# A change to a kernel

A Trainium2 kernel in raw Bass for eight cores. Each change is traced through the code before it is run; then its result is given, and at the end why.

## The inputs

From the reference program:

~~~python
D_MODEL = 1024
BATCH = 32
SEQ = 2048
DEPTH = 1
MIX_WIDTH = D_MODEL
POOL_WIDTH = MIX_WIDTH // 2
POOL_WINDOWS = (2, 4, 8, 16)
POOL_GROUPS = len(POOL_WINDOWS)
POOL_CH = POOL_WIDTH // POOL_GROUPS
SGU_WIDTH = MIX_WIDTH - POOL_WIDTH
SGU_HEADS = 4
SGU_HD = SGU_WIDTH // SGU_HEADS
CHUNK = 128
IN_COLS = POOL_WIDTH + 2 * SGU_WIDTH
D_FF = int(math.ceil((8 * D_MODEL / 3) / 256) * 256)
LN_EPS = 1e-5
DEEPNORM_ALPHA = float((2.0 * DEPTH) ** 0.25)
DEEPNORM_BETA = float((8.0 * DEPTH) ** -0.25)
kernel_name = "hybrid_pool_sgu_deepnorm_layer"
def setup_inputs(seed: int = 0) -> dict:
    key = jax.random.key(seed)
    ks = jax.random.split(key, 16)
    f32 = jnp.float32
    def nrm(k, shape, scale):
        return jax.random.normal(k, shape, f32) * scale
    return {
        "x": jax.random.normal(ks[0], (BATCH, SEQ, D_MODEL), f32),
        "w_in": nrm(ks[1], (DEPTH, D_MODEL, IN_COLS), D_MODEL ** -0.5),
        "pool_w": nrm(ks[2], (DEPTH, POOL_GROUPS, POOL_CH, POOL_CH), POOL_CH ** -0.5),
        "pool_scale": 1.0 + nrm(ks[3], (DEPTH, POOL_WIDTH), 0.1),
        "sgu_ln_g": 1.0 + nrm(ks[4], (DEPTH, SGU_WIDTH), 0.01),
        "sgu_ln_b": nrm(ks[5], (DEPTH, SGU_WIDTH), 0.01),
        "sgu_w": nrm(ks[6], (DEPTH, SGU_HEADS, CHUNK, CHUNK), CHUNK ** -0.5),
        "sgu_b": 1.0 + nrm(ks[7], (DEPTH, SGU_HEADS, CHUNK), 0.01),
        "w_out": nrm(ks[8], (DEPTH, MIX_WIDTH, D_MODEL), MIX_WIDTH ** -0.5 * DEEPNORM_BETA),
        "ln1_g": 1.0 + nrm(ks[9], (DEPTH, D_MODEL), 0.01),
        "ln1_b": nrm(ks[10], (DEPTH, D_MODEL), 0.01),
        "w_gate_up": nrm(ks[11], (DEPTH, D_MODEL, 2 * D_FF), D_MODEL ** -0.5),
        "w_down": nrm(ks[12], (DEPTH, D_FF, D_MODEL), D_FF ** -0.5 * DEEPNORM_BETA),
        "ln2_g": 1.0 + nrm(ks[13], (DEPTH, D_MODEL), 0.01),
        "ln2_b": nrm(ks[14], (DEPTH, D_MODEL), 0.01),
    }
~~~

## The kernel

This version passes the check below. Parts that the changes do not touch are left out, as marked.

~~~python
import numpy as np
from contextlib import ExitStack
import concourse.bass as bass
import concourse.mybir as mybir
from concourse.bass_utils import run_bass_kernel_spmd
F32 = mybir.dt.float32
F16 = mybir.dt.float16
AF = mybir.ActivationFunctionType
ALU = mybir.AluOpType
N_CORES = 8
D = 1024
SEQ = 2048
TOK = 4 * SEQ
T = 1024
NT = TOK // T
DFF = 2816
NJ = DFF // 128
NH = NJ // 2
ALPHA = float(2.0 ** 0.25)
# ... lines 20 to 25 left out
    def wait_ge(self, sem, value):
        if self.seen.get(sem.name, 0) < value:
            self.seen[sem.name] = value
            self.engine.wait_ge(sem, value)
SEMAPHORES = (
# ... lines 31 to 38 stand in the diff
GATE_HEAD = ((1, 0), (2, 0), (1, 1), (1, 2), (2, 1), (6, 0), (6, 1), (5, 0), (7, 0), (3, 0), (4, 0), (2, 2),
             (5, 1), (7, 1), (6, 2), (3, 1), (4, 1))
GATE_STEP = ((1, 0), (5, 1), (2, 0), (7, 1), (6, 0), (3, 1), (4, 1))
GATE_UP = GATE_HEAD + tuple((p, c - d) for c in range(3, NJ + 1) for p, d in GATE_STEP if c - d < NJ)
GATE_UP_AT = {x: i + 1 for i, x in enumerate(GATE_UP)}
N_GU = len(GATE_UP)
# ... lines 45 to 48 left out
XB = (5, 6, 7, 4)
YB = (0, 1, 2, 3)
PLAIN_BANKS = (5, 6, 7, 4, 0, 1, 2, 3)
KPARTS = ((0, 4), (4, 8), (8, 11))
# ... lines 53 to 56 left out
GATE0 = (0, 4, 1, 5, 2, 6, 3, 7)
GATE0_BANK = (0, 1, 2, 3, 0, 1, 2, 3)
FOLD_BANK = (5, 6, 7, 4, 5, 6, 7, 4)
# ... lines 60 to 74 stand in the diff
    return 2 * t + i // 4 + 1 if t + 1 < NT else 2 * t + i + 1
def n_sq1(t, b):
    return 16 * t + b + 1 - (8 if t == NT - 1 else 0)
# ... lines 78 to 85 left out
def chunk_table():
# ... lines 87 to 89 left out
        at[key] = (slot, had[slot])
    for t in range(NT):
        if t == NT - 2:
# ... lines 93 to 99 stand in the diff
        if t + 1 < NT:
            for i in range(4):
                put(("out", t + 1, i), (4 + n + i) % 7)
# ... lines 103 to 107 left out
def build_nc():
    nc = bass.Bass("TRN2", target_bir_lowering=False)
    def din(name, shape):
        return nc.dram_tensor(name, list(shape), F32, kind="ExternalInput").ap()
# ... lines 112 to 130 left out
    w_dn_d = din("w_down", [NH, 128, 4, 512])
# ... lines 132 to 134 left out
    scr_dn = nc.dram_tensor("scr_dn", [7, 128, NH * 512], F16, kind="Internal").ap()
    scr_in = nc.dram_tensor("scr_in", [6, 128, 2048], F16, kind="Internal").ap()
    scr_out = nc.dram_tensor("scr_out", [4, 128, 2048], F16, kind="Internal").ap()
    with ExitStack() as es:
        def sb(name, shape, dt):
            return es.enter_context(nc.sbuf_tensor("sb_" + name, list(shape), dt))
        aR = sb("a", [128, 2 * NJ * 512], F16)
        hT = sb("hT", [128, 7 * 2048], F16)
        H = sb("h", [128, 12, D], F32)
        M = sb("mix", [128, 8, T], F16)
        XS = sb("xs", [128, 8192], F16)
        ring = sb("ring", [128, 7 * 2048], F16)
# ... lines 147 to 151 left out
        wsT = sb("wsT", [128, 4, 128], F16)
# ... lines 153 to 157 left out
        halo = sb("halo", [128, 4, 16], F16)
# ... lines 159 to 161 left out
        stv = sb("stv", [128, 8, 12], F32)
        junk = sb("junk", [128, D], F16)
        ps = es.enter_context(nc.psum_tensor("ps", [128, 8, 512], F32))
# ... lines 165 to 177 stand in the diff
            return region[:, byte_lo // 2: byte_lo // 2 + n]
        def rw(s, lo=0, hi=2048):
            return ring[:, s * 2048 + lo: s * 2048 + hi]
        def rk4(s):
            return rw(s).rearrange("p (k c) -> p k c", k=4)
        def rk8(s):
            return rw(s).rearrange("p (k c) -> p k c", k=8)
        def gblk(j, i, n=1):
            o = (j % 4) * 3584 + i * 512
            return ring[:, o: o + n * 512]
        Xh = [XS[:, half * 4096:(half + 1) * 4096].rearrange("p (k t) -> p k t", k=8) for half in range(2)]
        A_HALF = NJ * 1024
        A11, A12, A21, A22 = 0, NH * 1024, A_HALF, A_HALF + NH * 1024
        E1 = 16384
        XP_O, XP_W, Y_O = 12288, 1280, 8192
        U_O, Z_O = A_HALF + 14336, A_HALF + 6144
# ... lines 194 to 205 left out
        def hTv(n, k0=0, k1=4):
# ... lines 207 to 211 left out
        fold = hv(hT, 20480, 4096)
        sguw32, mask32 = fv(hT, 0, 512), fv(hT, 2048, 512)
        sb16, bs32, pw32, pw16 = hv(hT, 4096, 512), fv(hT, 5120, 512), fv(hT, 7168, 512), hv(hT, 9216, 512)
# ... lines 215 to 220 left out
        def tmp(t):
            r = M2 if t == NT - 1 else XS
            return ([fv(r, q * 2048, 512) for q in range(2)], [fv(r, 4096 + q * 2048, 512) for q in range(2)],
                    [fv(r, 8192 + q * 2048, 512) for q in range(2)], [hv(r, 12288 + q * 1024, 512) for q in range(2)],
                    [hv(r, 14336 + q * 1024, 512) for q in range(2)])
        TMP = [tmp(t) for t in range(NT)]
        def a1v(j):
# ... lines 228 to 238 stand in the diff
            w = Once(e)
            def group(bank, pairs, start=True, stop=True):
                n = len(pairs)
                for i, (lhsT, rhs) in enumerate(pairs):
                    ins = e.matmul(ps[:, bank, :], lhsT=lhsT, rhs=rhs, start=start and i == 0,
# ... lines 244 to 247 left out
            def in_weights(t, i):
# ... lines 249 to 253 left out
                else:
                    s, n = CHUNK[("in", t, i)]
                    w.wait_ge(t_chunk[s], 16 * n)
            def x_half(t, half):
                if t:
                    w.wait_ge(t_x[half], 16 * t)
# ... lines 260 to 265 left out
            def v_stage(t):
                sl = [rk4(in_slot(t, i)) for i in range(2)]
                def pairs(b, k0, k1):
# ... lines 269 to 317 left out
            def setup():
# ... lines 319 to 330 left out
                for i in range(8):
                    dh, g = i // 4, i % 4
                    bank = FOLD_BANK[i]
# ... lines 334 to 341 left out
            def gate(t, k, bank):
                half, h = k // 4, k % 4
# ... lines 344 to 349 left out
            def out_stage(t):
                w.wait_ge(S["dM"], 4 * t + 4)
                for i in range(16):
                    dh, b = out_at(t, i)
# ... lines 354 to 381 left out
            def product(t, name, j):
# ... lines 383 to 406 left out
                elif name == 2:
                    if j:
                        w.wait_ge(S["ds1"], NJ * t + j)
                    elif t + 1 == NT:
                        w.wait_ge(S["ddn"], n_dd(t - 1, 27))
# ... lines 412 to 419 left out
                elif name == 7:
                    if j:
                        w.wait_ge(S["da1"], NJ * t + j)
                    elif t + 1 == NT:
                        w.wait_ge(S["ddn"], n_dd(t - 1, 23))
# ... lines 425 to 428 left out
                bank = 4 if name == 2 else 3 if name in (7, 4) else j % 3
                wv = gblk(j, blk).rearrange("p (k f) -> p k f", k=4)
                h = h_side(side)
                group(bank, [(wv[:, k, :], h[:, k, :]) for k in range(4)], name in (1, 2, 7),
                      True).then_inc(S["pgu"], 1)
            def gate_up(t):
                k = 0
                for n, (name, j) in enumerate(GATE_UP):
                    product(t, name, j)
                    c = j if name in (1, 2, 6) else j + 1
                    if n >= len(GATE_HEAD) and name in (2, 3) and t + 1 < NT and k < 8:
                        bank = 5 + (7 - k) % 3
# ... lines 441 to 444 left out
                        gate(t + 1, k, bank)
                        k += 1
                    if c == NJ and t:
                        down(t, n - (N_GU - 4))
# ... lines 449 to 478 stand in the diff
                k0, k1 = KPARTS[n // 4] if n < 12 else (0, NH)
                base = t - 1
                bank = (XB if phase in (0, 2, 4, 6) else YB)[i]
                for c in range(k0 // 4, (k1 + 3) // 4):
                    s, had = CHUNK[("dn", t, 3 * phase + c)]
                    w.wait_ge(t_chunk[s], 16 * had)
                if phase == 0:
                    src = hv(aR, A11, NH * 512)
                    w.wait_ge(S["dm1"], NJ * t + k1)
                    if k0 == 0 and i < 3:
                        w.wait_ge(S["dg1"], 8 * min(t + 2, NT))
                    elif k0 == 0:
                        w.wait_ge(S["ds1"], NJ * (t + 1))
                elif phase == 1:
                    src = hv(aR, A12, NH * 512)
                    w.wait_ge(S["dm1"], NJ * (t + 1))
                    w.wait_ge(S["al2"], NJ * (t + 1))
                    w.wait_ge(S["da1"], NJ * (t + 1))
                elif phase == 2:
                    src = hv(aR, A11, NH * 512)
                    w.wait_ge(S["das"], 24 * base + 18)
                    w.wait_ge(S["ddn"], n_dd(t, i))
                elif phase == 3:
                    src = hv(aR, A21, NH * 512)
                    if t + 2 == NT:
                        w.wait_ge(S["do"], 16 * (t + 1) + 13 + i)
                    else:
                        w.wait_ge(S["ddn"], n_dd(t, 4 + i))
                elif phase == 4:
                    src = hv(hT, E1, NH * 512)
                    w.wait_ge(S["ddn"], n_dd(t, 8 + i))
                elif phase == 5:
                    src = hv(aR, A22, NH * 512)
                    w.wait_ge(S["dm2"], NJ * (t + 1))
                    w.wait_ge(S["ddn"], n_dd(t, 12 + i))
                else:
                    src = hv(aR, A12, NH * 512)
                    w.wait_ge(S["das"], 24 * base + 24)
                    w.wait_ge(S["ddn"], n_dd(t, 16 + i))
                pairs = []
# ... lines 519 to 522 left out
                if k1 == NH:
                    ins.then_inc(S["pdn"], 1)
# ... lines 525 to 545 left out
        def act_program(e):
            w = Once(e)
            def gelu_v(t, b):
# ... lines 549 to 554 stand in the diff
            def copy_p(t, q):
                g, half = q // 2, q % 2
                w.wait_ge(S["pp"], 8 * t + q + 1)
                e.activation(out=xp[:, g, 16 + half * 512:16 + half * 512 + 512], in_=ps[:, q, :],
                             func=AF.Copy).then_inc(S["ap"], 1)
            def gelu_u(t, q, bank):
                c, half = q // 2, q % 2
                w.wait_ge(S["pu"], 8 * t + q + 1)
                e.activation(out=uv[:, c, half * 512:half * 512 + 512], in_=ps[:, bank, :],
# ... lines 564 to 576 left out
            def normalise(t, b):
                r = row1(t, b)
                w.wait_ge(S["qc1"], 2 * t + b // 4 + 1)
# ... lines 580 to 585 left out
            def copy1(t, j):
                w.wait_ge(S["pgu"], n_gu(t, 1, j))
                if j == 0:
                    w.wait_ge(S["pu"], 8 * min(t + 2, NT))
                e.activation(out=TMP[t][0][j % 2], in_=ps[:, j % 3, :], func=AF.Copy).then_inc(S["as1"], 1)
            def copy2(t, j):
                w.wait_ge(S["pgu"], n_gu(t, 6, j))
                if t or j > 1:
                    w.wait_ge(S["da1"], NJ * t + j - 1)
                e.activation(out=TMP[t][1][j % 2], in_=ps[:, j % 3, :], func=AF.Copy).then_inc(S["as2"], 1)
            def copy4(t, j):
                w.wait_ge(S["pgu"], n_gu(t, 5, j))
                if t or j > 1:
                    w.wait_ge(S["da2"], NJ * t + j - 1)
                e.activation(out=TMP[t][2][j % 2], in_=ps[:, j % 3, :], func=AF.Copy).then_inc(S["as4"], 1)
# ... lines 601 to 686 left out
        def dve_program(e):
            w = Once(e)
            def tt(out, in0, in1, op):
                return e.tensor_tensor(out=out, in0=in0, in1=in1, op=op)
# ... lines 691 to 706 left out
            def v_normal(t, b):
                w.wait_ge(S["qv2"], 4 * t + b // 2 + 1)
                e.tensor_scalar(out=zv[:, b, :], in0=gv[b % 4], scalar1=stv[:, b, 6:7], scalar2=stv[:, b, 9:10],
                                op0=ALU.subtract, op1=ALU.mult).then_inc(S["dzv"], 1)
            def pool_scan(t, g):
                odd, win = t % 2, WINDOWS[g]
                w.wait_ge(S["ap"], 8 * t + 2 * g + 2)
                w.wait_ge(S["qpad"], 4 * t + g + 1)
                w.wait_ge(S["dM"], 4 * t + g)
                if odd:
                    w.wait_ge(S["dyl"], 4 * (t // 2) + g + 1)
                e.tensor_tensor_scan(out=yv, data0=xp[:, g, 16:1040], data1=xp[:, g, 16 - win:1040 - win],
                                     initial=ylast[:, g:g + 1] if odd else 0.0, op0=ALU.add,
                                     op1=ALU.subtract).then_inc(S["dsc"], 1)
                w.wait_ge(S["dsc"], 4 * t + g + 1)
                if not odd:
                    e.tensor_copy(out=ylast[:, g:g + 1], in_=yv[:, T - 1:T]).then_inc(S["dyl"], 1)
                    w.wait_ge(S["tcw"], 16)
                    tt(yv[:, 0:16], yv[:, 0:16], cw[:, g, :], ALU.mult).then_inc(S["dcw"], 1)
            def pool_mix(t, g):
                if t % 2 == 0:
                    w.wait_ge(S["dcw"], 4 * (t // 2) + g + 1)
                e.scalar_tensor_tensor(out=M[:, g, :], in0=xp[:, g, 16:1040], scalar=-float(WINDOWS[g]), in1=yv,
                                       op0=ALU.mult, op1=ALU.add).then_inc(S["dM"], 1)
            def gate(t, k, bank):
                half, h = (k // 4, k % 4) if t else (GATE0[k] // 4, GATE0[k] % 4)
# ... lines 733 to 735 left out
                e.scalar_tensor_tensor(out=mixh(h, half).rearrange("p (q t) -> p q t", q=4),
                                       in0=ps[:, bank, :].rearrange("p (q t) -> p q t", q=4), scalar=sgT[:, h:h + 1],
                                       in1=Bsg[:, h:h + 1, :].broadcast_to([128, 4, 128]), op0=ALU.mult,
                                       op1=ALU.add).then_inc(S["dg1"], 1)
                w.wait_ge(S["dg1"], 8 * t + k + 1)
                w.wait_ge(S["au"], 8 * t + 2 * h + half + 1)
                tt(mixh(h, half), mixh(h, half), uv[:, h, half * 512:half * 512 + 512],
                   ALU.mult).then_inc(S["dg2"], 1)
            def mean1(t, b):
                r = row1(t, b)
                w.wait_ge(S["do"], 16 * t + (8 + b if t == NT - 1 else 8 * (b // 4) + b % 4 + 4) + 1)
                e.tensor_scalar(out=col(r, 2), in0=col(r, 0), scalar1=col(r, 1), scalar2=-1.0 / D, op0=ALU.add,
                                op1=ALU.mult).then_inc(S["dnm1"], 1)
# ... lines 749 to 755 stand in the diff
                    w.wait_ge(S["ddn"], n_dd(t, 24 + b))
                e.tensor_scalar(out=col(16 + b, 2), in0=col(16 + b, 0), scalar1=col(16 + b, 1), scalar2=-1.0 / D,
                                op0=ALU.add, op1=ALU.mult).then_inc(S["dnm2"], 1)
            def gain1(t, b):
# ... lines 760 to 762 left out
                e.scalar_tensor_tensor(out=hb, in0=hb, scalar=col(r, 2), in1=g1B[:], op0=ALU.add,
                                       op1=ALU.mult).then_inc(S["dx1"], 1)
            def shift1(t, b):
                hb, r = hrow(t, b), row1(t, b)
                w.wait_ge(S["tnorm"], 16 * 4)
                w.wait_ge(S["dx1"], 8 * t + b + 1)
                e.scalar_tensor_tensor(out=hb, in0=hb, scalar=col(r, 5), in1=b1B[:], op0=ALU.mult,
                                       op1=ALU.add).then_inc(S["dy1"], 1)
            def gain2(t, i):
# ... lines 772 to 775 left out
                e.scalar_tensor_tensor(out=hb, in0=hb, scalar=col(16 + b, 2), in1=g2B[:], op0=ALU.add,
                                       op1=ALU.mult).then_inc(S["dx2"], 1)
            def shift2(t, i):
                b = (4, 5, 6, 7, 0, 1, 2, 3)[i]
                hb = hrow(t, b)
                w.wait_ge(S["tnorm"], 16 * 4)
                w.wait_ge(S["qb2"], n_q2(t, i))
                w.wait_ge(S["dx2"], 8 * t + i + 1)
                e.scalar_tensor_tensor(out=hb, in0=hb, scalar=col(16 + b, 5), in1=b2B[:], op0=ALU.mult,
                                       op1=ALU.add).then_inc(S["dy2"], 1)
            def out_row(t, i):
                dh, b = out_at(t, i)
                s = row_slot(t, b)
                hh = hrow(t, b)[:, dh * 512:(dh + 1) * 512]
# ... lines 790 to 792 left out
                e.scalar_tensor_tensor(out=hh, in0=hh, scalar=ALPHA, in1=ps[:, out_bank(t, i), :], op0=ALU.mult, op1=ALU.add,
                                       accum_out=st[:, rr, dh:dh + 1]).then_inc(S["do"], 1)
            def affine(t, half):
                w.wait_ge(S["tsmall"], 16 * 8)
                w.wait_ge(S["tr%d" % half], 64 * (t + 1))
                for k in range(8):
                    v = hTv((("B11", "T3"), ("B21", "B22"))[k // 4][half], k % 4, k % 4 + 1)
                    e.tensor_scalar(out=v, in0=v, scalar1=g1T[:, k:k + 1], scalar2=b1T[:, k:k + 1], op0=ALU.mult,
                                    op1=ALU.add).then_inc(S["dA"], 1)
            def operand_sums(t, lo, hi):
                for n in range(lo, hi):
# ... lines 804 to 807 left out
                    w.wait_ge(S["dA"], 16 * t + 16)
                    if needs:
                        w.wait_ge(S["dT"], 8 * t + needs)
                    tt(hTv(out, a, a + 2), hTv(in0, a, a + 2), hTv(in1, a, a + 2),
                       ALU.subtract).then_inc(S["dT"], 1)
            def weight_sums(j):
# ... lines 814 to 816 left out
                tt(gblk(j, 3), gblk(j, 6), gblk(j, 5), ALU.add).then_inc(S["dsum"], 1)
                tt(gblk(j, 4), gblk(j, 0), gblk(j, 6), ALU.subtract).then_inc(S["dsum"], 1)
                w.wait_ge(S["dsum"], n + 1)
                tt(gblk(j, 2), gblk(j, 3), gblk(j, 0), ALU.subtract).then_inc(S["dsum"], 1)
                w.wait_ge(S["dsum"], n + 3)
                tt(gblk(j, 6), gblk(j, 1), gblk(j, 2), ALU.subtract).then_inc(S["dsum"], 1)
            def add1(t, j):
                w.wait_ge(S["as1"], NJ * t + j + 1)
                w.wait_ge(S["pgu"], n_gu(t, 2, j))
                tt(TMP[t][0][j % 2], ps[:, 4, :], TMP[t][0][j % 2], ALU.add).then_inc(S["ds1"], 1)
            def add2(t, j):
                w.wait_ge(S["as4"], NJ * t + j + 1)
                w.wait_ge(S["pgu"], n_gu(t, 7, j))
                tt(a2v(j), ps[:, 3, :], TMP[t][2][j % 2], ALU.add).then_inc(S["da2"], 1)
            def times2(t, j):
                w.wait_ge(S["da2"], NJ * t + j + 1)
                w.wait_ge(S["al2"], NJ * t + j + 1)
                tt(a2v(j), a2v(j), TMP[t][4][j % 2], ALU.mult).then_inc(S["dm2"], 1)
            def add_and_times1(t, j):
                w.wait_ge(S["as2"], NJ * t + j + 1)
# ... lines 837 to 844 stand in the diff
                tt(a1v(j), a1v(j), TMP[t][3][j % 2], ALU.mult).then_inc(S["dm1"], 1)
            def aside(t, c, part):
# ... lines 847 to 850 left out
                elif t + 1 == NT and c < 7:
                    (shift2 if part else gain2)(t - 1, c - 3)
                elif t + 1 == NT and part == 0 and c < 15:
                    (gain2 if c < 11 else shift2)(t - 1, 4 + (c - 7) % 4)
# ... lines 855 to 891 left out
            def down_row(t, phase, i):
                b, dh, first, last, bank = ((i, 0, 1, 0, XB), (i, 0, 0, 1, YB), (4 + i, 0, 1, 0, XB), (4 + i, 1, 1, 0, YB),
                                            (4 + i, 1, 0, 1, XB), (4 + i, 0, 0, 1, YB), (i, 1, 1, 1, XB))[phase]
                hh = hrow(t, b)[:, dh * 512:(dh + 1) * 512]
                w.wait_ge(S["dy1"], 8 * t + b + 1)
                w.wait_ge(S["pdn"], n_dn(t, phase, i))
                if not first:
                    w.wait_ge(S["ddn"], n_dd(t, 4 * (phase - 1) + i if phase < 5 else 8 + i))
                ins = e.scalar_tensor_tensor(out=hh, in0=hh, scalar=ALPHA if first else 1.0, in1=ps[:, bank[i], :],
# ... lines 901 to 912 stand in the diff
                def v(region, o):
                    return hv(region, o + f0 * 1024, (f1 - f0) * 512)
                if which == 0:
                    w.wait_ge(S["dm2"], NJ * (t + 1))
                    w.wait_ge(S["pgu"], N_GU * (t + 1))
                    ins = tt(v(hT, E1), v(aR, A21), v(aR, A22), ALU.add)
                elif which == 1:
                    w.wait_ge(S["dm1"], NJ * (t + 1))
                    w.wait_ge(S["das"], base + n + 1)
                    ins = tt(v(aR, A21), v(aR, A11), v(aR, A21), ALU.subtract)
                elif which == 2:
                    w.wait_ge(S["pdn"], n_dn(t, 0, 3))
                    w.wait_ge(S["das"], base + 6 + n + 1)
                    ins = tt(v(aR, A11), v(hT, E1), v(aR, A11), ALU.subtract)
                else:
                    w.wait_ge(S["pdn"], n_dn(t, 1, 3))
                    w.wait_ge(S["das"], base + 12 + n + 1)
                    ins = tt(v(aR, A12), v(aR, A12), v(aR, A11), ALU.subtract)
                ins.then_inc(S["das"], 1)
            def down(t):
                if t == 0:
# ... lines 934 to 946 stand in the diff
                        act_sum(t, which, n)
                for i in range(4):
# ... lines 949 to 991 left out
                for phase in range(4, 6):
                    for i in range(4):
                        down_row(t, phase, i)
                        if phase == 5:
                            mean2(t, i)
# ... lines 997 to 1005 left out
                if t == NT - 2:
                    for i in range(4, 8):
                        mean2(t, i)
            def out_stage(t):
                if t:
                    for i in range(4, 8):
# ... lines 1012 to 1018 stand in the diff
                    if i >= 12:
                        mean1(t, i - 8)
                    elif 4 <= i < 8:
                        mean1(t, i - 4)
            def in_stage(t):
                for b in range(8):
# ... lines 1025 to 1028 left out
                    if t == 2 and b in (5, 7):
                        shift2(0, 4 + (b - 5) // 2)
# ... lines 1031 to 1059 left out
        def pool_program(e):
            w = Once(e)
            e.memset(nhalf[:], -0.5).then_inc(S["qset"], 1)
            def v_rstd(t, p):
# ... lines 1064 to 1069 left out
                w.wait_ge(S["qv1"], 4 * t + p + 1)
                e.tensor_tensor(out=c(9), in0=c(8), in1=nhalf[:, 0:2].rearrange("p (n o) -> p n o", o=1),
                                op=ALU.pow).then_inc(S["qv2"], 1)
            def norm1(t, grp):
                r, n = row1(t, 4 * grp), 2 * t + grp + 1
                w.wait_ge(S["aq"], n_sq1(t, 4 * grp + 3))
                e.tensor_scalar(out=cols(r, 4, 4), in0=cols(r, 4, 3), scalar1=1.0 / D, scalar2=EPS, op0=ALU.mult,
                                op1=ALU.add).then_inc(S["qa1"], 1)
                w.wait_ge(S["qa1"], n)
                e.tensor_tensor(out=cols(r, 4, 5), in0=cols(r, 4, 4),
                                in1=nhalf[:, 0:4].rearrange("p (n o) -> p n o", o=1), op=ALU.pow).then_inc(S["qb1"], 1)
                w.wait_ge(S["qb1"], n)
                e.tensor_tensor(out=cols(r, 4, 6), in0=cols(r, 4, 2), in1=cols(r, 4, 5),
                                op=ALU.mult).then_inc(S["qc1"], 1)
            def norm2(t, i, n):
# ... lines 1085 to 1087 left out
                e.tensor_scalar(out=cols(r, n, 4), in0=cols(r, n, 3), scalar1=1.0 / D, scalar2=EPS, op0=ALU.mult,
                                op1=ALU.add).then_inc(S["qa2"], 1)
                w.wait_ge(S["qa2"], done)
                e.tensor_tensor(out=cols(r, n, 5), in0=cols(r, n, 4),
                                in1=nhalf[:, 0:n].rearrange("p (n o) -> p n o", o=1), op=ALU.pow).then_inc(S["qb2"], 1)
            def pads(t, g):
                w.wait_ge(S["pp"], 8 * t + 2 * g + 1)
                if t % 2:
                    w.wait_ge(S["qhalo"], 4 * (t // 2) + g + 1)
                    e.tensor_copy(out=xp[:, g, 0:16], in_=halo[:, g, :]).then_inc(S["qpad"], 1)
                else:
                    e.memset(xp[:, g, 0:16], 0.0).then_inc(S["qpad"], 1)
                    w.wait_ge(S["ap"], 8 * t + 2 * g + 2)
                    e.tensor_copy(out=halo[:, g, :], in_=xp[:, g, 1024:1040]).then_inc(S["qhalo"], 1)
# ... lines 1102 to 1106 left out
            def load_x(t, half):
                if t > 1:
                    if t == 2:
                        w.wait_ge(S["pdn"], 8 * (4 + 4 * half) + 1)
                    else:
                        w.wait_ge(S["pdn"], n_dn(t - 2, 2 + 2 * half, 0))
                    w.wait_ge(S["dm1"], NJ * (t - 1))
                    w.wait_ge(S["dm2"], NJ * (t - 1))
# ... lines 1115 to 1141 stand in the diff
                e.dma_start(out=rw(1 + k // 4, k % 4 * 512, k % 4 * 512 + 512),
                            in_=w_in_d[k // 4, :, k % 4 * 512:k % 4 * 512 + 512]).then_inc(S["tk%d" % k], 16)
                e.dma_start(out=Xh[0][:, k, :], in_=xT_d[0, 0, :, k * 512:(k + 1) * 512]).then_inc(S["tk%d" % k], 16)
# ... lines 1145 to 1149 left out
            e.dma_start(out=rw(3), in_=w_in_d[4]).then_inc(S["tw4"], 16)
            w.wait_ge(S["tx10"], 16)
            e.dma_start(out=rw(4), in_=w_in_d[5]).then_inc(S["tw5"], 16)
            w.wait_ge(S["tx11"], 16)
            e.dma_start(out=rw(5), in_=w_in_d[2]).then_inc(S["tw2"], 16)
            e.dma_start(out=sb16, in_=sbB_d).then_inc(S["tsb"], 16)
            w.wait_ge(S["tw4"], 16)
            e.dma_start(out=rw(6), in_=w_in_d[3]).then_inc(S["tw3"], 16)
# ... lines 1158 to 1163 left out
            load_x(1, 1)
# ... lines 1165 to 1167 left out
            for j in range(NJ):
                s = j % 4
                if j >= 4:
                    w.wait_ge(S["pgu"], n_gu(0, 4, j - 4))
                    w.wait_ge(t_gus[s][0], 16 * (j // 4))
                    w.wait_ge(t_gus[s][1], 16 * (j // 4))
                else:
                    for slot in COVER[s]:
                        if slot:
                            name, n = (("pv", 16), ("pv", 16), ("pp", 12), ("pp", 16), ("pu", 12), ("pu", 16))[slot - 1]
                            w.wait_ge(S[name], n)
# ... lines 1179 to 1189 stand in the diff
                    for u in range(4):
                        if s in COVER[u]:
# ... lines 1192 to 1204 stand in the diff
                        load_x(t + 2, 0)
                        load_x(t + 2, 1)
                if t == NT - 2:
# ... lines 1208 to 1214 left out
                norm2(t, 4, 4)
                if t + 2 < NT:
                    norm1(t + 1, 0)
# ... lines 1218 to 1233 stand in the diff
                    v = hT[:, o:o + 4096].rearrange("p (k t) -> p k t", k=8)
                    e.dma_start_transpose(out=v[:, :, (b % 4) * 128:(b % 4) * 128 + 128],
                                          in_=zrow(t, b)).then_inc(S["tr%d" % (b // 4)], 16)
            def load_rows(t, b):
                s = row_slot(t, b)
                if t == 0:
                    w.wait_ge(S["pp"], b + 1)
                elif t == NT - 1 and b >= 4:
                    w.wait_ge(S["dm1"], NJ * t)
                    w.wait_ge(S["dm2"], NJ * t)
                elif b >= 4:
                    w.wait_ge(t_store[s], 16 * t)
                elif t == 1:
                    w.wait_ge(S["po"], 16)
# ... lines 1248 to 1256 stand in the diff
                b = (4, 5, 6, 7, 0, 1, 2, 3)[i]
                s, r0 = row_slot(t, b), t * T + b * 128
                w.wait_ge(S["dy2"], 8 * t + i + 1)
                e.dma_start(out=out_d[r0:r0 + 128, :], in_=hrow(t, b)).then_inc(t_store[s], 16)
            def load_gate_up(t, j):
                s = j % 4
                if j >= 4:
                    w.wait_ge(S["pgu"], n_gu(t, 4, j - 4))
                elif t + 1 == NT:
                    w.wait_ge(S["pdn"], n_dn(t - 1, 5 if s < 2 else 6, 3))
# ... lines 1267 to 1275 left out
                    e.dma_start(out=gblk(j, i, n), in_=scr_gu[j, :, i * 512:(i + n) * 512]).then_inc(t_gu[s][q], 16)
            def store_gate_up(j):
                s = j % 4
# ... lines 1279 to 1284 stand in the diff
                if name == "dn":
                    w.wait_ge(S["pdn"], n_dn(t, n // 3, 3))
                else:
                    w.wait_ge(S["po"], 16 * t + 8 * (n // 2) + 8)
            def load_down(t, n):
                s = CHUNK[("dn", t, n)][0]
                phase, c = n // 3, n % 3
                if t == NT - 2 and n >= 7:
                    released(("dn", t, n))
                elif n < 7:
                    w.wait_ge(S["pgu"], n_gu(t, 4, ENDS_ON[s]))
                else:
# ... lines 1297 to 1310 stand in the diff
                    w.wait_ge(S["pdn"], n_dn(t - 1, (14 + n) // 3, 3))
                w.wait_ge(S["tsout"], 16 * 4)
                e.dma_start(out=rw(s), in_=scr_out[n]).then_inc(t_chunk[s], 16)
            def load_in(t, n):
                s = CHUNK[("in", t, n)][0]
# ... lines 1316 to 1322 stand in the diff
                e.dma_start(out=rw(s), in_=scr_in[IN_ORDER[n]]).then_inc(t_chunk[s], 16)
            e.dma_start(out=cw[:], in_=cw_d).then_inc(S["tcw"], 16)
# ... lines 1325 to 1331 left out
            for b in range(8):
                load_rows(0, b)
            for i, c in ((4, 2), (6, 3), (8, 0), (10, 1), (12, 4), (14, 5)):
# ... lines 1335 to 1339 left out
                e.dma_start(out=scr_in[c], in_=rw(1 + IN_ORDER.index(c))).then_inc(S["tsin"], 16)
# ... lines 1341 to 1347 left out
            for t in range(NT):
                for j in range(NJ):
                    if t:
                        load_gate_up(t, j)
                    if t == 0:
# ... lines 1353 to 1359 stand in the diff
                    elif t > 1 and t + 1 < NT and 13 <= j < 17:
# ... lines 1361 to 1371 stand in the diff
                            for b in range(4, 8):
                                load_rows(t + 1, b)
                        elif n == 20:
                            transposes(t + 1)
# ... lines 1376 to 1387 stand in the diff
                    for n in range(3):
                        load_in(t + 2, n)
                for b in range(4, 8):
                    load_rows(t + 1, b)
# ... lines 1392 to 1397 left out
            for s in range(12):
                w.wait_ge(t_store[s], 16 * (NT if 4 <= s < 8 else NT // 2))
# ... lines 1400 to 1467 left out
        in_maps.append(dict(shared, x=xc, xT=xT))
# ... lines 1469 to 1473 left out
~~~

## The check

Each version is built for the chip and then run in the instruction-level simulator with its race detector on. The run must end, and the outputs must be finite and agree with the reference within bounds. A version can fail by a data race, a semaphore race, a deadlock, NaN or inf, wrong values, a read of memory that it has not written, or a refusal by the build. The simulator fills memory that was never written with NaN and refuses most reads of bytes that still belong to an earlier tile.

## Change 1, to the kernel above

~~~diff
--- before.py
+++ after.py
@@ -31,8 +31,8 @@
     "pv pp pu pg pgu pdn po pset "
     "av ap au as1 as2 as4 al1 al2 aq az afold "
     "dws dpw dBsg dbs dba dzv dsc dyl dcw dM dg1 dg2 ds1 da2 dm2 da1 dm1 dT dsum ddn das dnm1 dnm2 "
-    "dx1 dy1 dx2 dy2 do dA "
-    "qset qhalo qpad qv1 qv2 qa1 qb1 qc1 qa2 qb2 qpr "
+    "dx1 dy1 dx2 dy2 do dA dpr "
+    "qset qhalo qpad qv1 qv2 qa1 qb1 qc1 qa2 qb2 "
     "tr0 tr1 tcw tsmall tsb twoutp twouts tnorm "
     "tk0 tk1 tk2 tk3 tk4 tk5 tk6 tk7 tx10 tx11 tw2 tw3 tw4 tw5 tsin tsout"
 ).split()
@@ -60,15 +60,15 @@
 LAST = tuple(("dn", NT - 2, i) for i in range(9)) + tuple(("out", NT - 1, i) for i in range(4)) + tuple(
     ("dn", NT - 2, i) for i in range(9, 21))
 LAST_SLOT = (4, 5, 6, 0, 1, 2, 3, 4, 5, 6, 0, 1, 2, 3, 0, 4, 5, 6, 1, 2, 3, 0, 4, 5, 6)
-PREP_BUF = (0, 1, 0, 1, 0, 1, 2, 0, 1, 0, 1)
-def n_prep(q, k):
-    return PREP_BUF[:k].count(q)
+PLAIN_SLOT = (4, 5, 6, 0, 1, 2, 3)
 def n_gu(t, name, j):
     return t * N_GU + GATE_UP_AT[(name, j)]
 def n_dn(t, phase, i):
     return (phase * 8 + i + 1) if t == 0 else 96 + 28 * (t - 1) + phase * 4 + i + 1
-def n_plain(chunk):
-    return 16 * ((1 if chunk % 6 == 5 else 2) + (2 if chunk >= 7 else 0))
+def n_sums(k):
+    return 16 * (k // 3 + 1)
+def n_pair(k):
+    return 16 if k == NH - 1 else 32
 def n_dd(t, i):
     return i + 1 if t == 0 else 16 + 28 * (t - 1) + i + 1
 def n_q2(t, i):
@@ -93,7 +93,7 @@
             for key, slot in zip(LAST, LAST_SLOT):
                 put(key, slot)
             continue
-        n = 21 if t else 12
+        n = 21 if t else 14
         if t:
             for i in range(21):
                 put(("dn", t, i), (4 + i) % 7)
@@ -165,13 +165,13 @@
         S = {n: es.enter_context(nc.semaphore("s_" + n)) for n in SEMAPHORES}
         def several(name, n):
             return [es.enter_context(nc.semaphore(f"s_{name}{i}")) for i in range(n)]
-        t_chunk, t_plain = several("chunk", 7), several("plain", 7)
+        t_chunk, t_plain = several("chunk", 7), several("plain", 6)
         t_gu = [several(f"gu{s}_", 2) for s in range(4)]
         t_gup = [several(f"gup{s}_", 2) for s in range(4)]
         t_gus = [several(f"gus{s}_", 2) for s in range(4)]
         t_row, t_store = several("row", 12), several("store", 12)
         t_x = several("x", 2)
-        t_prep, t_preps = several("prep", 3), several("preps", 3)
+        t_raw, t_sums = several("raw", 6), several("sums", 3)
         def fv(region, byte_lo, n):
             return region[:, byte_lo // 2: byte_lo // 2 + 2 * n].bitcast(F32)
         def hv(region, byte_lo, n):
@@ -228,11 +228,12 @@
             return hv(aR, j * 1024, 512)
         def a2v(j):
             return hv(aR, A_HALF + j * 1024, 512)
-        def prep_v(q, i, n=1):
-            if q == 2:
-                return hv(aR, 15360 + i * 1024, n * 512)
-            v = H[:, 2 * q:2 * q + 2, :].rearrange("p a c -> p (a c)").bitcast(F16)
-            return v[:, i * 512:(i + n) * 512]
+        def raw_v(k, i=0, n=4):
+            r, o = (ring, PLAIN_SLOT[k] * 2048) if k < 7 else (hT, (k - 7) * 2048)
+            return r[:, o + i * 512:o + (i + n) * 512]
+        def sums_v(k, i=0, n=4):
+            o = 8192 + (k % 3) * 2048
+            return hT[:, o + i * 512:o + (i + n) * 512]
         def mixh(h, half):
             return M[:, 4 + h, half * 512:half * 512 + 512]
         def pe_program(e):
@@ -449,30 +450,29 @@
                     elif c == NJ:
                         plain_down(n - (N_GU - 4))
             def plain_down(n):
-                chunk, b = n // 8, n % 8
-                dh, k0 = chunk // 6, (chunk % 6) * 2
+                step, q = n // 8, n % 8
+                k0 = step % 6 * 2
                 k1 = min(k0 + 2, NH)
-                s = (4 + chunk) % 7
-                bank = PLAIN_BANKS[b]
-                w.wait_ge(t_plain[s], n_plain(chunk))
-                w.wait_ge(S["dm1" if b < 4 else "dm2"], k1 + NH)
-                if chunk == 0:
-                    if b < 3:
+                half, dh = 1 - step // 6, q // 4
+                bank = PLAIN_BANKS[q]
+                w.wait_ge(t_plain[k0 // 2], n_pair(k0))
+                w.wait_ge(S["dm2" if half else "dm1"], k1 + NH)
+                if step == 0:
+                    if q < 3:
                         w.wait_ge(S["dg1"], 16)
-                    elif b == 3:
+                    elif q == 3:
                         w.wait_ge(S["ds1"], NJ)
                     else:
                         w.wait_ge(S["al2"], NJ)
                         w.wait_ge(S["da1"], NJ)
-                elif chunk == 6:
-                    w.wait_ge(S["ddn"], b + 1)
-                rv = rw(s, 0, (k1 - k0) * 1024).rearrange("p (k b c) -> p k b c", k=k1 - k0, b=2)
+                elif step == 6:
+                    w.wait_ge(S["ddn"], q + 1)
                 pairs = []
                 for k in range(k0, k1):
                     for x in range(2):
                         f = k + NH * (x if dh == 0 else 1 - x)
-                        o = (b // 4) * A_HALF + f * 1024 + (b % 4) * 256
-                        pairs.append((hv(aR, o, 128), rv[:, k - k0, x, :]))
+                        o = half * A_HALF + f * 1024 + (q % 4) * 256
+                        pairs.append((hv(aR, o, 128), raw_v(k, 2 * dh + x, 1)))
                 group(bank, pairs, k0 == 0, k1 == NH).then_inc(S["pdn"], 1)
             def down(t, n):
                 phase, i = (0, n % 4) if n < 12 else ((n - 8) // 4, n % 4)
@@ -549,6 +549,9 @@
                 w.wait_ge(S["pv"], 8 * t + b + 1)
                 if t == 1:
                     w.wait_ge(S["tsout"], 16 * 4)
+                if t == 2 and b == 0:
+                    for q in range(3):
+                        w.wait_ge(t_sums[q], n_sums(8 + (q + 1) % 3))
                 if b >= 4 or t:
                     w.wait_ge(S["dzv"], 8 * t + b - 3)
                 e.activation(out=gv[b % 4], in_=ps[:, b, :], func=AF.Gelu).then_inc(S["av"], 1)
@@ -749,7 +752,7 @@
             def mean2(t, i):
                 b = (4, 5, 6, 7, 0, 1, 2, 3)[i]
                 if t == 0:
-                    w.wait_ge(S["ddn"], 16)
+                    w.wait_ge(S["ddn"], b + 1 if b >= 4 else b + 13)
                 elif b >= 4:
                     w.wait_ge(S["ddn"], n_dd(t, 20 + b - 4))
                 else:
@@ -837,8 +840,6 @@
                 w.wait_ge(S["pgu"], n_gu(t, 4, j))
                 if j == 0 and t + 1 < NT:
                     w.wait_ge(S["qhalo"], 4 * ((t + 1) // 2 + 1))
-                if t == 1 and j == 15:
-                    w.wait_ge(t_preps[2], 16 * n_prep(2, NH))
                 tt(a1v(j), ps[:, 3, :], TMP[t][1][j % 2], ALU.add).then_inc(S["da1"], 1)
                 w.wait_ge(S["da1"], NJ * t + j + 1)
                 w.wait_ge(S["al1"], NJ * t + j + 1)
@@ -901,12 +902,24 @@
                                              op0=ALU.mult, op1=ALU.add,
                                              **({"accum_out": st[:, 16 + b, dh:dh + 1]} if last else {}))
                 ins.then_inc(S["ddn"], 1)
-            def down_plain_row(dh, b):
+            def down_plain_row(half, q):
+                b, dh = 4 * half + q % 4, q // 4
                 hh = H[:, b, dh * 512:(dh + 1) * 512]
                 w.wait_ge(S["dy1"], b + 1)
-                w.wait_ge(S["pdn"], 8 * (6 * dh + 5) + b + 1)
-                e.scalar_tensor_tensor(out=hh, in0=hh, scalar=ALPHA, in1=ps[:, PLAIN_BANKS[b], :], op0=ALU.mult,
+                w.wait_ge(S["pdn"], 8 * (6 * (1 - half) + 5) + q + 1)
+                e.scalar_tensor_tensor(out=hh, in0=hh, scalar=ALPHA, in1=ps[:, PLAIN_BANKS[q], :], op0=ALU.mult,
                                        op1=ALU.add, accum_out=st[:, 16 + b, dh:dh + 1]).then_inc(S["ddn"], 1)
+            def down_sums(k):
+                w.wait_ge(S["pgu"], N_GU)
+                w.wait_ge(t_plain[k // 2], n_pair(k))
+                if k >= 3:
+                    w.wait_ge(t_sums[k % 3], n_sums(k - 3))
+                tt(sums_v(k, 0, 1), raw_v(k, 2, 1), raw_v(k, 3, 1), ALU.subtract).then_inc(S["dpr"], 1)
+                tt(sums_v(k, 1, 1), raw_v(k, 3, 1), raw_v(k, 0, 1), ALU.subtract).then_inc(S["dpr"], 1)
+                w.wait_ge(S["dpr"], 4 * k + 2)
+                tt(sums_v(k, 2, 1), raw_v(k, 2, 1), sums_v(k, 1, 1), ALU.subtract).then_inc(S["dpr"], 1)
+                w.wait_ge(S["dpr"], 4 * k + 3)
+                tt(sums_v(k, 3, 1), raw_v(k, 1, 1), sums_v(k, 2, 1), ALU.subtract).then_inc(S["dpr"], 1)
             def act_sum(t, which, n):
                 f0, f1 = KSPLIT[n]
                 base = 24 * (t - 1)
@@ -934,13 +947,20 @@
                     for b in range(8):
                         gain1(0, b)
                         shift1(0, b)
-                    for dh in range(2):
-                        for b in range(8):
-                            down_plain_row(dh, b)
-                    for i in range(4):
-                        mean2(0, i)
+                        if b >= 2:
+                            down_sums(b - 2)
+                    for q in range(8):
+                        down_plain_row(1, q)
+                        if q >= 4:
+                            mean2(0, q - 4)
+                    for k in range(6, NH):
+                        down_sums(k)
                     for i in range(4):
                         gain2(0, i)
+                    for i in range(4):
+                        shift2(0, i)
+                    for q in range(8):
+                        down_plain_row(0, q)
                     return
                 for which in range(2):
                     for n in range(6):
@@ -1012,7 +1032,7 @@
                         mean2(t - 1, i)
                 for i in range(16):
                     out_row(t, i)
-                    if t and i < 4:
+                    if t > 1 and i < 4:
                         shift2(t - 1, i)
                     elif t and i in (5, 7, 9, 11):
                         gain2(t - 1, 4 + (i - 5) // 2)
@@ -1115,27 +1135,6 @@
                 else:
                     w.wait_ge(S["pu"], 8)
                 e.dma_start(out=XS[:, half * 4096:(half + 1) * 4096], in_=xT_d[t, half]).then_inc(t_x[half], 16)
-            def load_prep(k):
-                q = PREP_BUF[k]
-                if k < 2:
-                    w.wait_ge(t_store[2 * q], 16)
-                    w.wait_ge(t_store[2 * q + 1], 16)
-                elif n_prep(q, k) == 0:
-                    w.wait_ge(S["dM"], 4 * 3)
-                else:
-                    w.wait_ge(t_preps[q], 16 * n_prep(q, k))
-                e.dma_start(out=prep_v(q, 0, 4), in_=w_dn_d[k].rearrange("p b c -> p (b c)")).then_inc(t_prep[q], 16)
-            def sums_prep(k):
-                q = PREP_BUF[k]
-                w.wait_ge(t_prep[q], 16 * n_prep(q, k + 1))
-                for o, (out, in0, in1) in enumerate(((4, 3, 0), (5, 2, 4), (3, 2, 3), (6, 1, 5))):
-                    if o:
-                        w.wait_ge(S["qpr"], 4 * k + o)
-                    e.tensor_tensor(out=prep_v(q, out), in0=prep_v(q, in0), in1=prep_v(q, in1),
-                                    op=ALU.subtract).then_inc(S["qpr"], 1)
-                w.wait_ge(S["qpr"], 4 * k + 4)
-                e.dma_start(out=scr_dn[:, :, k * 512:(k + 1) * 512].rearrange("i p c -> p i c"),
-                            in_=prep_v(q, 0, 7).rearrange("p (i c) -> p i c", i=7)).then_inc(t_preps[q], 16)
             for k in range(8):
                 if k >= 5:
                     w.wait_ge(S["tk%d" % (k - 5)], 32)
@@ -1179,11 +1178,9 @@
                             w.wait_ge(S["tsin"], 16 * 6)
                 e.dma_start(out=gblk(j, 0, 2), in_=w_gu_d[j, :, 0:1024]).then_inc(t_gup[s][0], 16)
                 e.dma_start(out=gblk(j, 5, 2), in_=w_gu_d[j, :, 1024:2048]).then_inc(t_gup[s][1], 16)
-            for chunk in range(12):
-                dh, k0 = chunk // 6, (chunk % 6) * 2
-                k1 = min(k0 + 2, NH)
-                s = (4 + chunk) % 7
-                if chunk < 7:
+            for k in range(NH):
+                if k < 7:
+                    s = PLAIN_SLOT[k]
                     w.wait_ge(S["pgu"], n_gu(0, 4, ENDS_ON[s]))
                     if s == 5:
                         w.wait_ge(S["pgu"], n_gu(0, 4, 18))
@@ -1192,13 +1189,10 @@
                             for q in range(2):
                                 w.wait_ge(t_gus[u][q], 16 * (6 if u < 2 else 5))
                 else:
-                    w.wait_ge(S["pdn"], 8 * (chunk - 7) + 8)
-                rv = rw(s, 0, (k1 - k0) * 1024).rearrange("p (k b c) -> p k b c", k=k1 - k0, b=2)
-                for k in range(k0, k1):
-                    e.dma_start(out=rv[:, k - k0, :, :], in_=w_dn_d[k, :, 2 * dh:2 * dh + 2, :]).then_inc(t_plain[s], 16)
-                if chunk == 11:
-                    load_x(2, 0)
-                    load_x(2, 1)
+                    w.wait_ge(S["pgu"], N_GU)
+                e.dma_start(out=raw_v(k), in_=w_dn_d[k].rearrange("p b c -> p (b c)")).then_inc(t_plain[k // 2], 16)
+            load_x(2, 0)
+            load_x(2, 1)
             for t in range(NT):
                 if t:
                     if t + 2 < NT:
@@ -1218,16 +1212,14 @@
                     norm1(t + 1, 1)
                 if t + 2 < NT:
                     in_stage(t + 2)
-                if t == 0:
-                    for sums, loads in (((), (0, 1)), ((0, 1), (2, 3)), ((2, 3), (6, 4, 5)), ((4, 5, 6), (7, 8)),
-                                        ((7, 8), (9, 10)), ((9, 10), ())):
-                        for k in sums:
-                            sums_prep(k)
-                        for k in loads:
-                            load_prep(k)
         def sp_program(e):
             w = Once(e)
             def transposes(t):
+                if t == 1:
+                    w.wait_ge(S["pdn"], 96)
+                    w.wait_ge(S["dpr"], 4 * NH)
+                    for k in range(7, NH):
+                        w.wait_ge(t_raw[k // 2], n_pair(k))
                 for b in range(8):
                     w.wait_ge(S["az"], 8 * t + b + 1)
                     o = HB["B11" if b < 4 else "T3"] * 2048
@@ -1248,9 +1240,6 @@
                     w.wait_ge(S["tsout"], 16 * 4)
                 else:
                     w.wait_ge(t_store[s], 16 * (t // 2))
-                    if t == 2:
-                        w.wait_ge(t_preps[0], 16 * n_prep(0, NH))
-                        w.wait_ge(t_preps[1], 16 * n_prep(1, NH))
                 r0 = t * T + b * 128
                 e.dma_start(out=hrow(t, b), in_=x_d[r0:r0 + 128, :]).then_inc(t_row[s], 16)
             def store_rows(t, i):
@@ -1279,6 +1268,18 @@
                 for q, i, n in ((0, 0, 3), (1, 3, 4)):
                     w.wait_ge(S["dsum"], j * 4 + 3 + q)
                     e.dma_start(out=scr_gu[j, :, i * 512:(i + n) * 512], in_=gblk(j, i, n)).then_inc(t_gus[s][q], 16)
+            def store_down(k):
+                w.wait_ge(t_plain[k // 2], n_pair(k))
+                e.dma_start(out=scr_dn[0:3, :, k * 512:(k + 1) * 512].rearrange("i p c -> p i c"),
+                            in_=raw_v(k, 0, 3).rearrange("p (i c) -> p i c", i=3)).then_inc(t_raw[k // 2], 16)
+            def store_sums(k):
+                w.wait_ge(S["dpr"], 4 * k + 4)
+                e.dma_start(out=scr_dn[3:7, :, k * 512:(k + 1) * 512].rearrange("i p c -> p i c"),
+                            in_=sums_v(k).rearrange("p (i c) -> p i c", i=4)).then_inc(t_sums[k % 3], 16)
+            def plain_used(k):
+                w.wait_ge(S["pdn"], 8 * (6 + k // 2) + 8)
+                w.wait_ge(S["dpr"], 4 * k + 4)
+                w.wait_ge(t_raw[k // 2], n_pair(k))
             def released(key):
                 at = LAST.index(key)
                 name, t, n = [k for k, s in zip(LAST[:at], LAST_SLOT) if s == LAST_SLOT[at]][-1]
@@ -1297,14 +1298,15 @@
                     w.wait_ge(S["pdn"], n_dn(t, (n - 7) // 3, 3))
                 k0, k1 = KPARTS[c]
                 if t == 1:
-                    for q in range(3):
-                        w.wait_ge(t_preps[q], 16 * n_prep(q, k1))
+                    for k in range(k1):
+                        w.wait_ge(t_raw[k // 2], n_pair(k))
+                        w.wait_ge(t_sums[k % 3], n_sums(k))
                 e.dma_start(out=rw(s, 0, (k1 - k0) * 512),
                             in_=scr_dn[(0, 1, 5, 3, 4, 6, 2)[phase], :, k0 * 512:k1 * 512]).then_inc(t_chunk[s], 16)
             def load_out(t, n):
                 s = CHUNK[("out", t, n)][0]
                 if t == 1:
-                    w.wait_ge(S["pdn"], 8 * (5 + n) + 8)
+                    plain_used(n)
                 elif t == NT - 1:
                     released(("out", t, n))
                 else:
@@ -1316,7 +1318,7 @@
                 if n >= 3:
                     w.wait_ge(S["po"], 16 * (t - 1) + (12, 12, 16)[n - 3])
                 elif t == 2:
-                    w.wait_ge(S["pdn"], 8 * (9 + n) + 8)
+                    plain_used(4 + n)
                 else:
                     w.wait_ge(S["pdn"], n_dn(t - 2, 6, 3))
                 w.wait_ge(S["tsin"], 16 * 6)
@@ -1353,7 +1355,7 @@
                         store_gate_up(j)
                     if t == 0 and 8 <= j < 12:
                         load_rows(1, j - 8)
-                    elif 1 < t < NT - 1 and 17 <= j < 21:
+                    elif 0 < t < NT - 1 and 17 <= j < 21:
                         load_rows(t + 1, j - 17)
                     if t + 1 == NT and (7 <= j < 11 or 14 <= j < 18):
                         store_rows(t - 1, j - 7 if j < 11 else j - 10)
@@ -1361,11 +1363,6 @@
                         store_rows(t - 1, j - 9)
                     elif t == 1 and j < 4:
                         store_rows(0, 4 + j)
-                if t == 1:
-                    for n in range(4):
-                        load_down(1, n)
-                    for b in range(4):
-                        load_rows(2, b)
                 if t == NT - 2:
                     for n, (name, u, chunk) in enumerate(LAST):
                         if n == 7:
@@ -1376,12 +1373,21 @@
                         (load_down if name == "dn" else load_out)(u, chunk)
                     continue
                 if t:
-                    for n in range(4 if t == 1 else 0, 21):
+                    for n in range(21):
                         load_down(t, n)
                 if t + 1 == NT:
                     break
-                for n in range(4):
-                    load_out(t + 1, n)
+                if t == 0:
+                    for k in range(NH):
+                        store_down(k)
+                        if 0 < k < 8:
+                            store_sums(k - 1)
+                    for k in range(7, NH):
+                        load_out(1, k - 7)
+                        store_sums(k)
+                else:
+                    for n in range(4):
+                        load_out(t + 1, n)
                 for i in range(4):
                     store_rows(t, i)
                 if t + 2 < NT:
~~~

### Trace

1. Hunks in order.
   - `qpr` leaves and `dpr` enters `SEMAPHORES`. `PLAIN_SLOT`, `n_sums` and `n_pair` replace the prep helpers.
   - `chunk_table` gets `n = 14` for t = 0.
   - `t_plain` shrinks to 6. `t_raw` (6) and `t_sums` (3) replace `t_prep` and `t_preps`. `raw_v` and `sums_v` replace `prep_v`.
   - `plain_down` goes token half by token half (half 1 first) and computes both column halves per step.
   - `gelu_v(2, 0)` waits for `t_sums`. `mean2(0, i)` gets per-row `ddn` counts. One `t_preps` wait leaves `add_and_times1`.
   - `down_plain_row` is reindexed and `down_sums` is new on VectorE. `down(0)` is reordered and takes shift2(0, 0..3) out of out_stage(1).
   - Pool loses load_prep and sums_prep, and loads 11 whole rows.
   - SP gets `store_down`, `store_sums`, `plain_used`, extra waits in `transposes(1)`, and moved `load_rows(2)` and `load_down(1)`.

2. Space and shapes. `raw_v(k)` for k < 7 is one 2048-element ring slot. For k = 7..10 it is hT 0..8191. `sums_v` uses hT 8192 + (k % 3)*2048, ending at 14336, which is exactly `7 * 2048`. Semaphores change by 6 + 3 - 6 - 1 = +2. The printed names and arrays come to 155, under the 256 on the core (the Trainium skill's overview), of which some are reserved. The cast load fp32 to fp16 stays on the Pool queue, where the DMA page permits casts. The SP stores are fp16 to fp16.

3. Plain weights: does every matmul get the right block?
   - q = 0: dh = 0, x = 0, 1 uses `raw_v(k, 0)` and `raw_v(k, 1)` with f = k and k + 11.
   - q = 4: dh = 1, blocks 2 and 3 with f = k + 11 and k. The removed code took `2 * dh:2 * dh + 2` with the same f.
   - lhsT is `half * A_HALF + f * 1024 + (q % 4) * 256`, which is token block 4*half + q%4. `down_plain_row` has the same b and dh.
   - Step 0 is half 1 and waits `dm2` >= 13, covering f up to 12. Step 5 has k0 = 10 and k1 = 11, waits `dm2` >= 22, and `n_pair(10)` is 16 for a lone load.
   - Step 6 turns to `dm1`.
   The values agree.

4. Are paired increments ambiguous? `t_plain[0]` gets 16 from k = 0 and 16 from k = 1, and every reader waits for 32. `t_plain[3]` gets k = 6 (slot 3) and k = 7 (hT), again 32. `t_raw` uses the same pairs and the same totals. No wait asks for a partial value, so the DMA page's warning about two DMAs sharing one semaphore does not bite.

5. `t_sums`: store k and store k + 3 share one. `down_sums(3)` waits `t_sums[0]` >= 16 before it raises `dpr` to 16, and `store_sums(3)` waits for that 16. So the second store is issued only after the first completed. Final values are k = 9 on index 0 at 64, k = 10 on index 1 at 64, k = 8 on index 2 at 48. In `gelu_v`, q = 0, 1, 2 gives `n_sums(9)`, `n_sums(10)` and `n_sums(8)`, which match.

6. `down_sums` arithmetic. The old rows were 4 = w3 - w0, 5 = w2 - row 4, 3 = w2 - w3, 6 = w1 - row 5. New sums 0..3 are w2 - w3, w3 - w0, w2 - (w3 - w0) and w1 - that, stored to scr_dn rows 3..6. Rows 0..2 are raw. All seven match the index tuple in `load_down`. The waits `4 * k + 2` and `4 * k + 3` precede the dependent reads, as the VectorE page demands for a same-engine read-after-write.

7. PSUM banks. Step 0 keeps the dg1, ds1, al2 and da1 guards for the same banks. Step 6 q waits `ddn` >= q + 1, raised by the VectorE read of that same bank. The second pass gives `ddn` 9..16 in the same bank order as before. `mean2(0, 0)` has b = 4 and waits for 5. Row(1, 4), the second column half of b = 4, is increment 5. For b = 0 the wait is 13, and row(0, 4) is increment 13.

8. Can the early matmuls hang? `plain_down(0..3)` run inside gate_up(0), after products (5,21), (7,21), (3,21) and (4,21). They now need both k = 0 and k = 1, so slots 4 and 5. With blocks of 3584 elements, those slots are covered by j % 4 = 2 and 3, last used at j = 18 and 19. (4,19) is issued at c = 20, before c = 22. Pool issues k = 0 and 1 ahead of the loads that wait for later products. Step 3 needs k = 7, which waits for `N_GU`, but it comes after gate_up. No cycle.

9. The long chain in `down(0)`.
   - `down_sums(0..5)` need stores 0..2, which SP interleaves after `store_down(1)`, `store_down(2)` and so on.
   - SP then waits in `load_out(1, 0)` for pdn 56. That needs step 6, which needs ddn 1..8, and VectorE raises those before `down_sums(6)`.
   - `down_sums(10)` needs `store_sums(7)`, just after that load. pdn 64 for `load_out(1, 2)` needs no more of VectorE.
   - shift2(0, 0) needs Pool's norm2, behind `load_x(2, 1)` and its pdn 65, which is step 8. That too depends only on ddn 8.
   - The squares behind norm2 follow mean2(0, 0..3), already issued. Their ScalarE lines and Pool's norm2 call are left out. The old order had gain2(0, 0..3) at the end of down(0), before out_stage(1).
   No printed wait closes a loop.

10. Ring reuse. With n = 14, out chunks land on (18 + i) % 7 = 4, 5, 6, 0, the slots of raw 0..3. `plain_used(n)` waits for the second-pass matmul, the sums and the raw store. `load_in(2, 0..2)` waits for raw 4..6, slots 1, 2, 3. The placing line for "in" is left out, but continuing the rotation gives 1, 2, 3.

11. hT reuse, the riskiest place.
   - Pool writes hT 0..8191 after `N_GU`, so no gate/up matmul still reads it. `down_sums` waits for the same count.
   - `transposes(1)` waits for pdn 96, dpr 44 and raw stores 7..10, covering every printed reader of blocks 0..3.
   - Does it also overwrite sums still being stored? It waits for no `t_sums`. HB is left out. Each half writes two adjacent blocks, four in all, and the waits chosen fit blocks 0..3.
   - The upper three blocks are next written by gelu_v(2), by ScalarE's normalise(1, 4) and normalise(1, 5) behind it, or by the operand sums. The first is guarded by the ScalarE wait. VectorE's stage 2 follows `av`, so later VectorE writes are ordered if operand sums come after it. That order is not printed.

12. Removed guards. The H and aR prep buffers are gone, so the `t_preps` waits in `load_rows(2)` and `add_and_times1` have nothing to guard. `load_rows(2, 0..3)` at j = 17..20 still waits `t_store` >= 16, whose stores were issued at j < 4. `load_down(1)` waits `t_raw` and `t_sums` for every k < k1 before reading scr_dn.

13. Shift2 bookkeeping. shift2(0, 0..3) runs once, in down(0), since out_stage now demands t > 1. It precedes `store_rows(0, 0..3)`, which wait dy2 1..4. Later shifts keep their order.

14. Weighing. No fault was found in the printed lines. The riskiest new access is `sums_v` in hT being stored while stage 2 starts, closed by `w.wait_ge(t_sums[q], n_sums(8 + (q + 1) % 3))`. The remaining doubt is hT's unseen layout. The forecast is a pass.

Verdict before the run: it passes the check (chance of passing: 83 in 100).

### Result

The version passed the check. It also gave the right result on a Trainium2 chip.

## Why change 1 passed

A near version deadlocked:

~~~text
DeadlockException: Deadlock detected!
simulate(): machine quiescent with 5 timeline(s) still parked — deadlock:
  Core 0: DVE waits for an instruction of its own.
  Core 0: DVE is stuck at I-5726 (EventSemaphore, just before kernel.py:760): s_ddn (Sem138) is 5 and must be >= 8. DVE I-5729 (TensorScalarPtr, kernel.py:910) would add 1, but comes 3 instructions after this wait, on the same engine; 206 more instructions would add to it.
[cut]
~~~

From that version to this one:

~~~diff
--- before.py
+++ after.py
@@ -753,5 +753,5 @@
                 b = (4, 5, 6, 7, 0, 1, 2, 3)[i]
                 if t == 0:
-                    w.wait_ge(S["ddn"], 8 if b >= 4 else 16)
+                    w.wait_ge(S["ddn"], b + 1 if b >= 4 else b + 13)
                 elif b >= 4:
                     w.wait_ge(S["ddn"], n_dd(t, 20 + b - 4))
~~~

The place easiest to break is `mean2(0, q - 4)` in `down(0)`. It is now issued inside the loop over `down_plain_row(1, q)`, so VectorE waits on counts that VectorE itself adds while rows that add to them are still to be issued. At q = 4 exactly five rows have been issued, and `b + 1` with b = 4 asks for 5. At q = 5, 6 and 7 it asks for 6, 7 and 8, each the count of the row just issued. Rows of half 0 come second: block b finishes at 8 + 4 + b + 1, which is `b + 13`.

The near version asked for 8 whenever `b >= 4`. Its message shows `s_ddn` at 5 with the wait at 8. VectorE I-5729, at the instruction of `down_plain_row`, would be the next increment, yet it stands three instructions behind the wait on the same engine. That is row (1, 5). The other 206 also come later: 5 + 1 + 206 = 212, or 16 + 28 * 7.

The kernel before the change waited for 16, but issued `mean2(0, i)` only after all sixteen rows, so its count was already in front of it.

The deciding rule is that an in-order engine cannot wait for an increment it issues later. The message shows it, and the Trainium skill calls VectorE's queue strict FIFO.

The trace in hindsight. The forecast was right. Step 7 decided it: `mean2(0, 0)` waits for 5 and row (1, 4) makes increment 5; b = 0 waits for 13 and row (0, 4) makes it. Both recount. It tested only the first row of each half, and did not say that a larger count would stop VectorE on itself. 

Steps 9, 10 and 11 leaned on left-out lines: ScalarE's squares and Pool's `norm2` call, the placing of the "in" chunks, and HB with the place of the operand sums. The pass settles these doubts for the simulated run, and the chip run gave the right result.

To carry over. When a wait is moved into the loop whose instructions, on the same in-order engine, raise its semaphore, count the increments issued before it on each trip and check that the wait asks for no more.
